# Rebalancing of the weight low-part work between Pool and Vector around the output projection, with small reorderings of Tensor-engine work

A Trainium2 kernel in raw Bass, reviewed for correctness before it was run.

## The reference

~~~python
import jax, jax.numpy as jnp
from jax import lax
import numpy as np
D_MODEL = 1024
BATCH = 1
SEQ = 512
DEPTH = 2
RMS_EPS = 1e-6
NEG_INF = -1e30
Q_BLOCK = 128
GLA_HEADS = 4
GLA_DK = 64
GLA_DV = 128
GLA_GATE_RANK = 16
GLA_TAU = 16.0
GLA_CHUNK = 64
DSA_HEADS = 4
DSA_HEAD_DIM = 64
IDX_HEADS = 8
IDX_DIM = 32
DSA_TOPK = 256
MLA_HEADS = 4
MLA_Q_RANK = 192
MLA_KV_RANK = 128
MLA_NOPE_DIM = 64
MLA_ROPE_DIM = 32
MLA_V_DIM = 64
MLA_QK_DIM = MLA_NOPE_DIM + MLA_ROPE_DIM
ROPE_THETA = 10000.0
D_FF = 4 * D_MODEL
GLA_WIDTH = GLA_HEADS * GLA_DV
DSA_WIDTH = DSA_HEADS * DSA_HEAD_DIM
MLA_WIDTH = MLA_HEADS * MLA_V_DIM
D_MIX = GLA_WIDTH + DSA_WIDTH + MLA_WIDTH
IN_SPLITS = (
    GLA_HEADS * GLA_DK,
    GLA_HEADS * GLA_DK,
    GLA_WIDTH,
    GLA_WIDTH,
    GLA_GATE_RANK,
    DSA_WIDTH,
    DSA_WIDTH,
    DSA_WIDTH,
    IDX_HEADS * IDX_DIM,
    IDX_DIM,
    IDX_HEADS,
    MLA_Q_RANK,
    MLA_KV_RANK,
    MLA_ROPE_DIM,
)
D_IN = sum(IN_SPLITS)
kernel_name = "hybrid_gla_dsa_mla_parallel_heads"
def rms_norm(x, gain):
    xf = x.astype(jnp.float32)
    y = xf * lax.rsqrt(jnp.mean(xf * xf, axis=-1, keepdims=True) + RMS_EPS)
    return (y * gain.astype(jnp.float32)).astype(x.dtype)
def rotary(x, pos):
    half = x.shape[-1] // 2
    inv_freq = ROPE_THETA ** (-jnp.arange(half, dtype=jnp.float32) / half)
    ang = pos.astype(jnp.float32)[:, None] * inv_freq[None, :]
    cos = jnp.cos(ang)[None, :, None, :]
    sin = jnp.sin(ang)[None, :, None, :]
    xf = x.astype(jnp.float32)
    x1, x2 = xf[..., :half], xf[..., half:]
    return jnp.concatenate([x1 * cos - x2 * sin, x2 * cos + x1 * sin], axis=-1).astype(x.dtype)
def split_columns(proj):
    outs, start = [], 0
    for width in IN_SPLITS:
        outs.append(proj[..., start:start + width])
        start += width
    return outs
def gla_chunked(q, k, v, log_a):
    B, S, H, DK = q.shape
    DV = v.shape[-1]
    C = GLA_CHUNK
    N = S // C
    def chunks(t):
        return t.astype(jnp.float32).reshape(B, N, C, H, t.shape[-1]).transpose(0, 1, 3, 2, 4)
    qc = chunks(q) * (DK ** -0.5)
    kc, vc, gc = chunks(k), chunks(v), chunks(log_a)
    b = jnp.cumsum(gc, axis=3)
    b_end = b[:, :, :, -1:, :]
    q_dec = qc * jnp.exp(b)
    k_inv = kc * jnp.exp(-b)
    causal = jnp.tril(jnp.ones((C, C), dtype=bool))
    scores = jnp.where(causal, jnp.einsum('bnhcd,bnhsd->bnhcs', q_dec, k_inv), 0.0)
    o_intra = jnp.einsum('bnhcs,bnhsv->bnhcv', scores, vc)
    k_end = kc * jnp.exp(b_end - b)
    state_inc = jnp.einsum('bnhcd,bnhcv->bnhdv', k_end, vc)
    chunk_decay = jnp.exp(b_end[:, :, :, 0, :])
    def step(state, inp):
        dec, inc = inp
        return dec[..., None] * state + inc, state
    init = jnp.zeros((B, H, DK, DV), jnp.float32)
    _, s_prev = lax.scan(step, init, (jnp.moveaxis(chunk_decay, 1, 0), jnp.moveaxis(state_inc, 1, 0)))
    s_prev = jnp.moveaxis(s_prev, 0, 1)
    o = o_intra + jnp.einsum('bnhcd,bnhdv->bnhcv', q_dec, s_prev)
    return o.transpose(0, 1, 3, 2, 4).reshape(B, S, H, DV)
def to_blocks(t, nb):
    return jnp.moveaxis(t.reshape((t.shape[0], nb, Q_BLOCK) + t.shape[2:]), 1, 0)
def dsa_attention(q, k, v, iq, ik, iw):
    B, S, H, Dh = q.shape
    L = k.shape[1]
    top_k = min(DSA_TOPK, L // 4)
    nb = S // Q_BLOCK
    key_pos = jnp.arange(L)
    starts = jnp.arange(nb) * Q_BLOCK
    gather = jax.vmap(lambda table, idx: table[idx])
    scale = Dh ** -0.5
    def one_block(args):
        qb, iqb, iwb, t0 = args
        q_pos = t0 + jnp.arange(Q_BLOCK)
        rel = jax.nn.relu(jnp.einsum('bqhd,bsd->bqhs', iqb, ik))
        score = jnp.einsum('bqhs,bqh->bqs', rel, iwb).astype(jnp.float32)
        visible = key_pos[None, :] <= q_pos[:, None]
        score = jnp.where(visible[None], score, NEG_INF)
        _, idx = lax.top_k(score, top_k)
        valid = idx <= q_pos[None, :, None]
        k_sel = gather(k, idx)
        v_sel = gather(v, idx)
        logits = jnp.einsum('bqhd,bqkhd->bqhk', qb, k_sel).astype(jnp.float32) * scale
        logits = jnp.where(valid[:, :, None, :], logits, NEG_INF)
        p = jax.nn.softmax(logits, axis=-1).astype(v.dtype)
        return jnp.einsum('bqhk,bqkhd->bqhd', p, v_sel)
    out = lax.map(one_block, (to_blocks(q, nb), to_blocks(iq, nb), to_blocks(iw, nb), starts))
    return jnp.moveaxis(out, 0, 1).reshape(B, S, H, Dh)
def causal_block_attention(q, k, v):
    B, S, H, Dq = q.shape
    Dv = v.shape[-1]
    L = k.shape[1]
    nb = S // Q_BLOCK
    key_pos = jnp.arange(L)
    starts = jnp.arange(nb) * Q_BLOCK
    scale = Dq ** -0.5
    def one_block(args):
        qb, t0 = args
        q_pos = t0 + jnp.arange(Q_BLOCK)
        logits = jnp.einsum('bqhd,bshd->bhqs', qb, k).astype(jnp.float32) * scale
        visible = key_pos[None, :] <= q_pos[:, None]
        logits = jnp.where(visible[None, None], logits, NEG_INF)
        p = jax.nn.softmax(logits, axis=-1).astype(v.dtype)
        return jnp.einsum('bhqs,bshd->bqhd', p, v)
    out = lax.map(one_block, (to_blocks(q, nb), starts))
    return jnp.moveaxis(out, 0, 1).reshape(B, S, H, Dv)
def token_mix(h, pos, w_in, gla_gate_up, gla_gate_bias, gla_out_norm,
              dsa_q_norm, dsa_k_norm, dsa_out_norm,
              mla_q_latent_norm, mla_kv_latent_norm, mla_w_uq, mla_w_ukv,
              mla_q_norm, mla_k_norm, mla_out_norm, w_out):
    B, S, _ = h.shape
    proj = h @ w_in
    (g_q, g_k, g_v, g_gate, g_lr, d_q, d_k, d_v,
     i_q, i_k, i_w, m_cq, m_ckv, m_kr) = split_columns(proj)
    def heads(t, n):
        return t.reshape(B, S, n, t.shape[-1] // n)
    log_a = jax.nn.log_sigmoid((g_lr @ gla_gate_up + gla_gate_bias).astype(jnp.float32)) / GLA_TAU
    o_gla = gla_chunked(heads(g_q, GLA_HEADS), heads(g_k, GLA_HEADS),
                        heads(g_v, GLA_HEADS), heads(log_a, GLA_HEADS)).astype(h.dtype)
    o_gla = rms_norm(o_gla, gla_out_norm).reshape(B, S, GLA_WIDTH) * jax.nn.silu(g_gate)
    q_d = rms_norm(heads(d_q, DSA_HEADS), dsa_q_norm)
    k_d = rms_norm(heads(d_k, DSA_HEADS), dsa_k_norm)
    v_d = heads(d_v, DSA_HEADS)
    idx_w = i_w * ((IDX_HEADS * IDX_DIM) ** -0.5)
    o_dsa = dsa_attention(q_d, k_d, v_d, heads(i_q, IDX_HEADS), i_k, idx_w)
    o_dsa = rms_norm(o_dsa, dsa_out_norm).reshape(B, S, DSA_WIDTH)
    q_m = heads(rms_norm(m_cq, mla_q_latent_norm) @ mla_w_uq, MLA_HEADS)
    kv_m = heads(rms_norm(m_ckv, mla_kv_latent_norm) @ mla_w_ukv, MLA_HEADS)
    k_nope, v_m = kv_m[..., :MLA_NOPE_DIM], kv_m[..., MLA_NOPE_DIM:]
    k_rope = jnp.broadcast_to(m_kr[:, :, None, :], (B, S, MLA_HEADS, MLA_ROPE_DIM))
    q_m = rms_norm(q_m, mla_q_norm)
    k_m = rms_norm(jnp.concatenate([k_nope, k_rope], axis=-1), mla_k_norm)
    q_m = jnp.concatenate([q_m[..., :MLA_NOPE_DIM], rotary(q_m[..., MLA_NOPE_DIM:], pos)], axis=-1)
    k_m = jnp.concatenate([k_m[..., :MLA_NOPE_DIM], rotary(k_m[..., MLA_NOPE_DIM:], pos)], axis=-1)
    o_mla = causal_block_attention(q_m, k_m, v_m)
    o_mla = rms_norm(o_mla, mla_out_norm).reshape(B, S, MLA_WIDTH)
    return jnp.concatenate([o_gla, o_dsa, o_mla], axis=-1) @ w_out
def squared_relu_mlp(h, w_up, w_down):
    return jnp.square(jax.nn.relu(h @ w_up)) @ w_down
def setup_inputs(seed: int = 0) -> dict:
    key = jax.random.key(seed)
    ks = jax.random.split(key, 24)
    f32 = jnp.float32
    def dense(k, shape, fan_in, scale=1.0):
        return jax.random.normal(k, shape, f32) * (scale * fan_in ** -0.5)
    def gain(k, shape):
        return 1.0 + 0.02 * jax.random.normal(k, shape, f32)
    res_scale = (2 * DEPTH) ** -0.5
    return {
        "x": jax.random.normal(ks[0], (BATCH, SEQ, D_MODEL), f32),
        "attn_norm": gain(ks[1], (DEPTH, D_MODEL)),
        "w_in": dense(ks[2], (DEPTH, D_MODEL, D_IN), D_MODEL),
        "gla_gate_up": dense(ks[3], (DEPTH, GLA_GATE_RANK, GLA_HEADS * GLA_DK), GLA_GATE_RANK),
        "gla_gate_bias": 0.1 * jax.random.normal(ks[4], (DEPTH, GLA_HEADS * GLA_DK), f32),
        "gla_out_norm": gain(ks[5], (DEPTH, GLA_HEADS, GLA_DV)),
        "dsa_q_norm": gain(ks[6], (DEPTH, DSA_HEAD_DIM)),
        "dsa_k_norm": gain(ks[7], (DEPTH, DSA_HEAD_DIM)),
        "dsa_out_norm": gain(ks[8], (DEPTH, DSA_HEADS, DSA_HEAD_DIM)),
        "mla_q_latent_norm": gain(ks[9], (DEPTH, MLA_Q_RANK)),
        "mla_kv_latent_norm": gain(ks[10], (DEPTH, MLA_KV_RANK)),
        "mla_w_uq": dense(ks[11], (DEPTH, MLA_Q_RANK, MLA_HEADS * MLA_QK_DIM), MLA_Q_RANK),
        "mla_w_ukv": dense(ks[12], (DEPTH, MLA_KV_RANK, MLA_HEADS * (MLA_NOPE_DIM + MLA_V_DIM)), MLA_KV_RANK),
        "mla_q_norm": gain(ks[13], (DEPTH, MLA_QK_DIM)),
        "mla_k_norm": gain(ks[14], (DEPTH, MLA_QK_DIM)),
        "mla_out_norm": gain(ks[15], (DEPTH, MLA_HEADS, MLA_V_DIM)),
        "w_out": dense(ks[16], (DEPTH, D_MIX, D_MODEL), D_MIX, res_scale),
        "mlp_norm": gain(ks[17], (DEPTH, D_MODEL)),
        "w_up": dense(ks[18], (DEPTH, D_MODEL, D_FF), D_MODEL),
        "w_down": dense(ks[19], (DEPTH, D_FF, D_MODEL), D_FF, res_scale),
    }
def reference(x, attn_norm, w_in, gla_gate_up, gla_gate_bias, gla_out_norm,
              dsa_q_norm, dsa_k_norm, dsa_out_norm,
              mla_q_latent_norm, mla_kv_latent_norm, mla_w_uq, mla_w_ukv,
              mla_q_norm, mla_k_norm, mla_out_norm, w_out,
              mlp_norm, w_up, w_down):
    pos = jnp.arange(x.shape[1], dtype=jnp.int32)
    for l in range(DEPTH):
        h = rms_norm(x, attn_norm[l])
        x = x + token_mix(h, pos, w_in[l], gla_gate_up[l], gla_gate_bias[l], gla_out_norm[l],
                          dsa_q_norm[l], dsa_k_norm[l], dsa_out_norm[l],
                          mla_q_latent_norm[l], mla_kv_latent_norm[l], mla_w_uq[l], mla_w_ukv[l],
                          mla_q_norm[l], mla_k_norm[l], mla_out_norm[l], w_out[l])
        h = rms_norm(x, mlp_norm[l])
        x = x + squared_relu_mlp(h, w_up[l], w_down[l])
    return x
_drawn_inputs = setup_inputs
def setup_inputs(seed=0):
    import zlib
    import numpy as np
    out = dict(_drawn_inputs(seed))
    spreads = {}
    factors = {'gla_gate_bias': 3.843,
     'gla_out_norm': 6.698,
     'dsa_q_norm': 6.673,
     'dsa_k_norm': 6.726,
     'dsa_out_norm': 6.32,
     'mla_q_latent_norm': 7.266,
     'mla_kv_latent_norm': 4.711,
     'mla_q_norm': 6.879,
     'mla_k_norm': 7.346,
     'mla_out_norm': 5.911,
     'mlp_norm': 3.119}
    for name, (base, spread) in spreads.items():
        noise = np.random.default_rng([zlib.crc32(name.encode()), seed]).standard_normal(out[name].shape)
        drawn = base * np.exp(spread * noise) if base else spread * noise
        out[name] = __import__('jax').numpy.asarray(drawn.astype(out[name].dtype))
    for name, factor in factors.items():
        out[name] = (out[name] * factor).astype(out[name].dtype)
    return out
~~~

## The kernel before

This version passed the check below.

Parts that the change does not touch are left out, as marked.

~~~python
from contextlib import ExitStack
import numpy as np
import concourse.bass as bass
from concourse import mybir
F32 = mybir.dt.float32
F32R = mybir.dt.float32r
ALU = mybir.AluOpType
ACT = mybir.ActivationFunctionType
P = 128
T = 512
D = 1024
KB = D // P
TB = T // P
DEPTH = 2
D_FF = 4096
EPS = 1e-6
NEG = -1e30
TAKEN = -3e38
GLA_H, GLA_DK, GLA_DV, RANK, TAU, CHUNK = 4, 64, 128, 16, 16.0, 64
H, DH = 4, 64
IDX_H, IDX_D = 8, 32
MIXED = [0, 1, 6, 7, 2, 3, 4, 5]
MIX_OF = [("gla", 0), ("gla", 1), ("out", 0), ("out", 1), ("gla", 2), ("gla", 3), ("out", 2), ("out", 3), ("out", 4)]
TOPK = min(256, T // 4)
SEL_AT = {1: 0, 2: 2 * P, 3: 5 * P, 4: 9 * P}
Q_RANK, KV_RANK, NOPE, ROPE = 192, 128, 64, 32
QK = NOPE + ROPE
NCHUNK = T // CHUNK
_WIDTHS = [256, 256, 512, 512, RANK, 256, 256, 256, IDX_H * IDX_D, IDX_D, IDX_H, Q_RANK, KV_RANK, ROPE]
_C = np.concatenate([[0], np.cumsum(_WIDTHS)]).tolist()
GQ, GK, GV, GG, GLR, DQ, DK, DV, IQ, IK, IW, CQ, CKV, KR, D_IN = _C
UNITS = ["iq0", "iq1", "small", "dv", "dv", "dv", "cq", "ckv", "dq0", "dq1", "dk0", "dk1",
         "gq0", "gq1", "gk0", "gk1", "gg0", "gg1", "gg2", "gg3", "gv", "gv", "gv", "gv"]
N_IN = len(UNITS)
N_OUT = KB
GROUPS = D_FF // (8 * P)
N_MLP = GROUPS * 16
N_UNIT = N_IN + N_OUT + N_MLP
AHEAD = 2
WARM = 16
POOL_LOW = range(6, N_IN)
DVW = H * DH + IDX_H + RANK
DV_BLOCKS = [(0, 3), (3, 6), (6, 8)]
G_ATTN, G_MLP, G_BIAS, G_GLA, G_DQ, G_DK, G_DSA, G_QLAT, G_KVLAT, G_MQ, G_MK, G_MLA, G_MKN = (
    0, 8, 16, 18, 22, 23, 24, 26, 28, 29, 30, 31, 33)
W_GATE = 40
W_UQ = W_GATE + 256
W_UK = W_UQ + 2 * H * P
W_UV = W_UK + H * NOPE
N_PAR = W_UV + H * DH
C_ID = 0
C_BLK = C_ID + P
C_ROT = C_BLK + P
C_EPS = C_ROT + ROPE
C_GM = C_EPS + 1
C_CAUSAL = C_GM + P
C_SCAN = C_CAUSAL + T
C_COS = C_SCAN + T
N_CONST = C_COS + T
class Sem:
    def __init__(self, ctx, nc, name, per, start=0):
        self.sem = ctx.enter_context(nc.semaphore(name))
        self.per, self.start = per, start
    def at(self, layer, k):
        return self.sem, layer * self.per + (self.start + k + 1)
N_ATT = 2 * H * TB
LEAD, LAG, PLANES = 3, 2, 4
PAIR = 2 * TB
SCORE_SLOT = {2: 1}
OUT_SLOT = {1: 0, 6: 1}
STAT_SLOT = {j + 2 + half: 2 * pr + half for j, pr in OUT_SLOT.items() for half in range(2)}
CHOSEN_SLOT = {2: 1, 4: 2, 5: 3}
GATE_SLOT = {6: 0, 7: 1, 27: 2, 28: 3}
N_MLA = H * TB
TURNING = [f"lg{j}" for j in range(LEAD)]
for _j in range(N_MLA):
    TURNING += [f"lg{_j + LEAD}"] if _j + LEAD < N_MLA else []
    TURNING += [f"gs{2 * SCORE_SLOT[_j] + i}" for i in range(2)] if _j in SCORE_SLOT else []
    TURNING += [f"gst{STAT_SLOT[_j]}"] if _j in STAT_SLOT else []
PAIR_LEAD = 4
TAIL = []
for _j in range(N_MLA - PAIR_LEAD, N_ATT):
    if _j % 2 == 0 and _j + PAIR_LEAD < N_ATT:
        TAIL += [(f"lg{i}", (3, 7, 2, 6)[i % 4]) for i in (_j + PAIR_LEAD, _j + PAIR_LEAD + 1)]
    if _j % PAIR == LAG + 3:
        TAIL += [(f"aost{_j // PAIR - 1}", 6)]
TAIL += [("aost3", 7), ("aost4", 3)]
LATE, SOON = slice(0, P), slice(P, T)
def part_of(j):
    pr, r = divmod(j % N_MLA, 2 * TB)
    qb, hp = divmod(r, 2)
    return pr, (TB - 1 - qb if j >= N_ATT - PAIR else qb), hp
USES = (
    [("iq0", 0), ("iq1", 1), ("small", 2), ("xstat", 3), ("rcol", 3),
     ("dv0", 4), ("dv1", 5), ("dv2", 6), ("dv3", 7), ("cq", 1), ("glr", 6)]
    + [(f"rel{i}", 2 + i % 4) for i in range(3 * IDX_H)]
    + [("ckv", 0), ("gz0", 6), ("gz1", 7), ("dq0", 1), ("cqst", 6), ("ckvst", 7)]
# ... lines 98 to 112 left out
NO_FILL = ("ao0", "ao1", "ao2", "ao3", "ao4")
class Banks:
    def __init__(self, ctx, nc):
# ... lines 116 to 120 left out
        self.t = [ctx.enter_context(nc.psum_tensor(f"bank{b}", [P, T], F32)) for b in range(8)]
        self.fill = [ctx.enter_context(nc.semaphore(f"bank{b}_filled")) for b in range(8)]
        self.free = [ctx.enter_context(nc.semaphore(f"bank{b}_freed")) for b in range(8)]
# ... lines 124 to 138 left out
NORMS = (["cqst", "ckvst", "dqst0", "mqst0", "dqst1", "mqst1", "dkst0", "mqst2", "dkst1", "mqst3"]
         + ["mkst0", "mkst1"] + [f"gst{h}" for h in range(GLA_H)]
         + [f"aost{b}" for b in range(5)])
N_NORM = len(NORMS)
VEC_LINKS = 400
ACT_LINKS = 2
def build_trunk(nc, x_in, stream, params, consts, out):
    with ExitStack() as ctx:
        base = nc.sbuf_base if isinstance(nc.sbuf_base, int) else nc.sbuf_base()
        slab = ctx.enter_context(nc.sbuf_tensor("slab", [P, 207 * 256], F32))
# ... lines 149 to 230 left out
        B = Banks(ctx, nc)
        def S(name, per=1, start=0):
            return Sem(ctx, nc, name, per, start)
        x_loaded = [ctx.enter_context(nc.semaphore(f"x_loaded{d}")) for d in range(KB)]
        half_loaded = ctx.enter_context(nc.semaphore("half_loaded"))
        const_loaded = ctx.enter_context(nc.semaphore("const_loaded"))
        gains_loaded = ctx.enter_context(nc.semaphore("gains_loaded"))
        par_loaded = ctx.enter_context(nc.semaphore("par_loaded"))
        raw_loaded = [ctx.enter_context(nc.semaphore(f"raw_loaded{i}")) for i in range(2)]
        out_stored = ctx.enter_context(nc.semaphore("out_stored"))
        half_high = S("half_high", 0)
        half_low = S("half_low", 0)
        hi_ready = S("hi_ready", N_UNIT)
        lo_ready = S("lo_ready", N_UNIT, start=2)
        token_spent = S("token_spent", 5)
        x_ready = S("x_ready", 8 * GROUPS, start=8)
# ... lines 247 to 251 left out
        last_added = ctx.enter_context(nc.semaphore("last_added"))
# ... lines 253 to 287 left out
        def unit_done(l, u):
            if u >= N_IN:
                return B.filled(l, f"out{u - N_IN}")
            if UNITS[u] == "dv":
                return B.filled(l, "dv3") if u == 5 else token_spent.at(l, u - 3)
# ... lines 293 to 295 left out
        passed = ctx.enter_context(nc.semaphore("passed"))
# ... lines 297 to 302 left out
        REL = [(qb, h) for qb in (3, 2, 1) for h in range(IDX_H)]
# ... lines 304 to 306 left out
        def _(sp):
# ... lines 308 to 312 left out
            with sp.Fori(1, DEPTH * N_UNIT // 2) as i:
                for s in range(2):
                    sp.wait_ge(lo_ready.sem, 2 * i + (s + 1))
                    sp.dma_start(raw[:, s], stream[2 * i + s]).then_inc(raw_loaded[s], 16)
            for d in range(KB):
# ... lines 318 to 324 left out
        def _(pool):
# ... lines 326 to 340 left out
            for l in range(DEPTH):
# ... lines 342 to 349 left out
                pool.memset(gqp[:], 0.0).then_inc(zeroed.sem, 1)
                pool.wait_ge(*lo_ready.at(l, POOL_LOW[0] + AHEAD - 1))
                for u in POOL_LOW:
                    pool.wait_ge(*hi_ready.at(l, u + AHEAD))
                    pool.tensor_tensor(wl[:, u % 2], raw[:, u % 2], wh[:, u % 2], ALU.subtract)\
                        .then_inc(lo_ready.sem, 1)
                    if u == 19:
                        pool.wait_ge(*B.filled(l, "mv1"))
# ... lines 358 to 379 left out
        def _(pe):
            def weights_ready(l, u):
                pe.wait_ge(*lo_ready.at(l, u))
            def n_block(k):
                return slice(k * P, (k + 1) * P)
            def feature_unit(l, u, name, act_h, act_l, order=range(KB), before=None):
                s = u % 2
                if (l, u) != (0, 0):
# ... lines 388 to 391 left out
                for n, k in enumerate(order):
                    if before is not None:
                        before(k)
                    wk_h, wk_l = wh[:, s, n_block(k)], wl[:, s, n_block(k)]
                    last = n == len(order) - 1
# ... lines 397 to 435 left out
            for l in range(DEPTH):
                def x_part(k):
# ... lines 438 to 443 left out
                    pe.wait_ge(*xl_ready.at(l, k))
                def unit(u, before=None):
                    feature_unit(l, u, UNITS[u], xgh, xgl, before=before)
                def total(name, half):
                    pe.wait_ge(*sq_summed.at(l, half * KB + KB - 1))
# ... lines 449 to 483 left out
                        tb = 2 * i + j
                        m = pe.matmul(B[name][:, j * 256:(j + 1) * 256], ckvn[:, tb * P:(tb + 1) * P], vcols,
                                      start=True, stop=True)
                    m.then_inc(*B.on_fill(name))
                pe.wait_ge(*dn_freed[0].at(l, -1))
                alone(pe)
                unit(0, before=x_part)
                pe.wait_ge(*dn_freed[1].at(l, -1))
                alone(pe)
                unit(1)
                unit(2)
                total("xstat", 0)
                def column_factor():
                    pe.wait_ge(*rb_ready.at(l, 0))
                    pe.wait_ge(*B.vacant(l, "rcol"))
                    for tb in range(TB):
                        m = pe.transpose(B["rcol"][:, tb * P:(tb + 1) * P], rb[:, tb * P:(tb + 1) * P], ident)
                    m.then_inc(*B.on_fill("rcol"))
                token_units(l, 3, DV_BLOCKS, DVW, "dv", between=column_factor)
                pe.wait_ge(*B.freed(l, "iq1"))
                pe.wait_ge(*ik_ready.at(l, 3))
                def relevance(g):
                    for i in range(4 * g, 4 * g + 4):
                        pe.wait_ge(*B.vacant(l, f"rel{i}"))
                    for i in range(4 * g, 4 * g + 4):
                        qb, h = REL[i]
                        n = (qb + 1) * P
                        r = slice(32 * (h % 4), 32 * (h % 4) + 32)
                        pe.matmul(B[f"rel{i}"][:, 0:n], iqT[r, h // 4, qb * P:(qb + 1) * P], ikr[r, 0:n],
                                  start=True, stop=True).then_inc(*B.on_fill(f"rel{i}"))
                def midway(g):
                    return lambda k: relevance(g) if k == KB // 2 else None
                unit(6, before=midway(0))
                pe.wait_ge(*B.freed(l, "dv1"))
                pe.wait_ge(*B.freed(l, "dv3"))
                pe.wait_ge(*B.vacant(l, "glr"))
                for tb in range(TB):
                    m = pe.transpose(B["glr"][0:RANK, tb * P:(tb + 1) * P],
                                     dvt[:, tb, DVW - RANK:DVW], ident)
                m.then_inc(*B.on_fill("glr"))
                relevance(1)
                unit(7, before=midway(2))
                pe.wait_ge(*B.freed(l, "glr"))
                for pr in range(2):
                    pe.wait_ge(*B.vacant(l, f"gz{pr}"))
                    pe.matmul(B[f"gz{pr}"][:], par[:, W_GATE + pr * P:W_GATE + (pr + 1) * P], glrs[:],
                              start=True, stop=True).then_inc(*B.on_fill(f"gz{pr}"))
                relevance(3)
                unit(8, before=midway(4))
                pe.wait_ge(*nsq_ready.at(l, 0))
                pe.wait_ge(*B.vacant(l, "cqst"))
                pe.wait_ge(*rows_ready.at(0, 4))
                pe.matmul(B["cqst"][:], ones[:], sqb[:, 0], start=True, stop=False)
                pe.matmul(B["cqst"][:], low_rows[:], lnb[:], start=False, stop=True)\
                    .then_inc(*B.on_fill("cqst"))
                stat(l, "ckvst", ones[:], sq_of("ckvst"))
                unit(9, before=midway(5))
                stat(l, "dqst0", blk, sq_of("dqst0"))
                mla_q(0)
                unit(10)
                mla_q_stat(0)
                stat(l, "dqst1", blk, sq_of("dqst1"))
                mla_q(1)
                unit(11)
                mla_q_stat(1)
                stat(l, "dkst0", blk, sq_of("dkst0"))
                mla_q(2)
                unit(12)
                mla_q_stat(2)
                stat(l, "dkst1", blk, sq_of("dkst1"))
                mla_q(3)
                unit(13)
                mla_q_stat(3)
                pe.wait_ge(*krg_ready.at(l, 0))
                pe.wait_ge(*B.vacant(l, "krot"))
                alone(pe)
                pe.matmul(B["krot"][QK:P], con[64:QK, C_ROT:C_ROT + ROPE], kT[64:QK, 2],
                          start=True, stop=True, tile_position=(64, QK)).then_inc(*B.on_fill("krot"))
                mla_k(0)
                unit(14)
                mla_k_stat(0)
                mla_k(1)
                unit(15)
                mla_k_stat(1)
                mla_v(0)
                unit(16)
                mla_v(1)
                unit(17)
                unit(18)
                for pr in range(2):
                    pe.wait_ge(*kend_ready.at(l, pr))
                    pe.wait_ge(*B.vacant(l, f"ketr{pr}"))
                    for tb in range(TB):
                        m = pe.transpose(B[f"ketr{pr}"][:, tb * P:(tb + 1) * P],
                                         tf[:, pr, tb * P:(tb + 1) * P], ident)
                    m.then_inc(*B.on_fill(f"ketr{pr}"))
                unit(19)
                token_units(l, 20, [(0, 2), (2, 4), (4, 6), (6, 8)], GLA_H * GLA_DV, "gv")
                pe.wait_ge(*B.freed(l, "gq1"))
                pe.wait_ge(*B.freed(l, "gk1"))
                def gla_scores(pr):
                    for hp in range(2):
                        pe.wait_ge(*B.vacant(l, f"gs{2 * pr + hp}"))
                    alone(pe)
                    for c in range(NCHUNK):
                        r = slice(CHUNK * (c % 2), CHUNK * (c % 2) + CHUNK)
                        keys = slice(c * CHUNK, (c + 1) * CHUNK)
                        for hp in range(2):
                            h, k = 2 * pr + hp, slice(GLA_DK * hp, GLA_DK * hp + GLA_DK)
                            m = pe.matmul(B[f"gs{h}"][r, c // 2 * CHUNK:(c // 2 + 1) * CHUNK],
                                          kinv[k, pr, keys], gqp[k, h, keys], start=True, stop=True)
                            if c == NCHUNK - 1:
                                m.then_inc(*B.on_fill(f"gs{h}"))
# ... lines 597 to 661 left out
                FIRST_OUT = {N_ATT - 1: (0, 3), N_ATT: (3, 5)}
                def first_out(d, n0, n1):
                    s, name = (N_IN + d) % 2, f"out{d}"
                    if n0 == 0:
                        weights_ready(l, N_IN + d)
                        pe.wait_ge(*B.vacant(l, name))
                    for n in range(n0, n1):
                        k = MIXED[n]
                        pe.wait_ge(*mix_ready.at(l, n if n < KB - 1 else KB))
                        wk_h, wk_l = wh[:, s, n_block(k)], wl[:, s, n_block(k)]
                        pe.matmul(B[name][:], wk_l, xgh[:, k], start=(n == 0), stop=False)
                        pe.matmul(B[name][:], wk_h, xgh[:, k], start=False, stop=False)
                        m = pe.matmul(B[name][:], wk_h, xgl[:, k], start=False, stop=(n == KB - 1))
                    if n1 == KB:
                        m.then_inc(*B.on_fill(name))
                gla_scores(0)
                for j in range(LEAD):
                    logits(j)
                def increments(pr):
                    for half in range(2):
                        name = f"inc{pr}{half}"
                        pe.wait_ge(*B.vacant(l, name))
                        for c in range(4 * half, min(4 * half + 4, NCHUNK - 1)):
                            for hp in range(2):
                                h = 2 * pr + hp
                                m = pe.matmul(B[name][hp * 64:(hp + 1) * 64, (c % 4) * P:(c % 4 + 1) * P],
                                              ke[:, c % 2, c // 2, h * GLA_DK:(h + 1) * GLA_DK],
                                              gvt[:, c // 2, h * GLA_DV:(h + 1) * GLA_DV], start=True, stop=True)
                        m.then_inc(*B.on_fill(name))
                for tb in range(TB):
                    pe.wait_ge(*B.freed(l, f"gv{tb}"))
                pe.wait_ge(*B.freed(l, "ketr1"))
                increments(0)
                for j in range(N_ATT + LAG):
                    if j + LEAD < N_MLA:
                        logits(j + LEAD)
                    if j in SCORE_SLOT:
                        gla_scores(SCORE_SLOT[j])
                    if j < N_ATT:
                        turn(j)
                    if j == 0:
                        increments(1)
                    if j in STAT_SLOT:
                        h = STAT_SLOT[j]
                        stat(l, f"gst{h}", ones[:], sq_of(f"gst{h}"))
                    if j % PAIR == LAG + 3 and j > PAIR:
                        b = j // PAIR - 1
                        stat(l, f"aost{b}", blk, sq_of(f"aost{b}"))
                    if j in OUT_SLOT:
                        gla_out(OUT_SLOT[j])
                    if j >= LAG and (j - LAG) % 2 == 1:
                        weigh_pair(j - LAG - 1)
                    if j % 2 == 0 and N_MLA <= j + PAIR_LEAD < N_ATT:
                        logits_pair(j + PAIR_LEAD)
                    if j in FIRST_OUT:
                        first_out(0, *FIRST_OUT[j])
                stat(l, "aost3", blk, sq_of("aost3"), cols=SOON)
                first_out(0, 5, KB - 1)
                stat(l, "aost4", blk, sq_of("aost4"), cols=LATE)
                first_out(1, 0, 5)
                first_out(0, KB - 1, KB)
                first_out(1, 5, KB)
                for d in range(2, KB):
                    feature_unit(l, N_IN + d, f"out{d}", xgh, xgl, order=MIXED)
                def mlp_unit(s, waits, src_h, src_l, filled, before=None):
                    for w in waits:
                        pe.wait_ge(*w)
                    for k in range(KB):
                        if before is not None:
                            before(k)
                        pe.matmul(B.t[s][:], wl[:, s, n_block(k)], src_h[:, k], start=(k == 0), stop=False)
                        pe.matmul(B.t[s][:], wh[:, s, n_block(k)], src_h[:, k], start=False, stop=False)
                        m = pe.matmul(B.t[s][:], wh[:, s, n_block(k)], src_l[:, k], start=False, stop=(k == KB - 1))
                    m.then_inc(filled.sem, 1)
                def up_group(g, before=None):
                    with pe.Fori(0, 4) as p:
                        for s in range(2):
                            mlp_unit(s, [(lo_ready.sem, l * N_UNIT + g * 16 + p * 2 + (N_IN + N_OUT + s + 3)),
                                         (up_freed[s].sem, l * 16 + g * 4 + p + 1),
                                         (dn_freed[s].sem, l * 16 + g * 4 + 1)],
                                     xmh, xml, up_filled[s], before if s == 0 else None)
                def down_group(g):
                    def hidden_part(k):
                        if k == 0:
                            pe.wait_ge(hl_ready.sem, l * 32 + g * 8 + (KB - 2 + 2))
                        if k >= KB - 2:
                            pe.wait_ge(hl_ready.sem, l * 32 + g * 8 + (k + 3))
                    with pe.Fori(0, 4) as p:
                        for s in range(2):
                            mlp_unit(s, [(lo_ready.sem, l * N_UNIT + g * 16 + p * 2 + (N_IN + N_OUT + 8 + s + 3)),
                                         (up_freed[s].sem, l * 16 + g * 4 + 5),
                                         (dn_freed[s].sem, l * 16 + g * 4 + p + 1)],
                                     hh, hl, dn_filled[s], hidden_part if s == 0 else None)
                def gained_part(k):
                    if k == 0:
                        pe.wait_ge(*xl_ready.at(l, 2 * KB - 3))
                    if k >= KB - 2:
                        pe.wait_ge(*xl_ready.at(l, KB + k))
                alone(pe)
                up_group(0, gained_part)
                total("mstat", 1)
                alone(pe)
                down_group(0)
                with pe.Fori(1, GROUPS) as g:
                    up_group(g)
                    down_group(g)
        @block.scalar
        def _(act):
            act.dma_start(par[:, 0:W_GATE], params[0][:, 0:W_GATE]).then_inc(gains_loaded, 16)
            for d in (0, 1, 3, 5):
                act.dma_start(x[:, d], x_in[:, d]).then_inc(x_loaded[d], 16)
            act.wait_ge(*ones_ready.at(0, 0))
            def split(s, loads):
                act.wait_ge(raw_loaded[s], 16 * loads)
                act.activation(wh[:, s], raw[:, s], ACT.Copy).then_inc(hi_ready.sem, 1)
            act.preload_act_table_set("natural_log_exp_and_others")
            def gained_high(k, dst, g):
                act.activation(dst[:, k], x[:, k], ACT.Copy, scale=gain(g + k)).then_inc(xh_ready.sem, 1)
# ... lines 780 to 792 left out
            for k in range(KB):
                if k == 1:
                    act.wait_ge(raw_loaded[0], 16)
                    act.activation(wh[:, 0, T:2 * T], raw[:, 0, T:2 * T], ACT.Copy).then_inc(hi_ready.sem, 1)
                act.wait_ge(x_loaded[k], 16)
                gained_high(k, xgh, G_ATTN)
# ... lines 799 to 804 left out
            for l in range(DEPTH):
# ... lines 806 to 810 left out
                def next_unit(u):
                    act.wait_ge(*unit_done(l, u))
                    split(u % 2, l * (N_UNIT // 2) + ((u + AHEAD) // 2 + 1))
                def square(name, src, rows=slice(0, P), wait=None):
                    if wait is not None:
# ... lines 816 to 854 left out
                def tasks(u):
# ... lines 856 to 954 left out
                    if u == 22:
                        for tb in range(TB):
                            act.wait_ge(*B.filled(l, f"gv{tb}"))
                            act.activation(gvt[:, tb], B[f"gv{tb}"][:], ACT.Copy, scale=rcol[:, tb:tb + 1])\
                                .then_inc(*B.on_read(f"gv{tb}"))
                for u in range(N_IN):
                    if (l, u) != (0, 0):
                        next_unit(u)
# ... lines 963 to 1014 left out
                for d in range(KB):
                    next_unit(N_IN + d)
                    act.wait_ge(*B.freed(l, f"out{d}"))
                    gained(l, 1, d, xmh, G_MLP)
# ... lines 1019 to 1035 left out
                if not final:
                    act.wait_ge(par_loaded, 16 * l + 32)
                for d in range(KB - AHEAD if final else KB):
                    p, s = divmod(d, 2)
                    act.wait_ge(dn_filled[s].sem, l * 16 + (GROUPS - 1) * 4 + p + 1)
# ... lines 1041 to 1045 left out
        def _(vec):
            for sem in (lo_ready, xl_ready, nrs_ready, nrs_used, weighed, hl_ready, *up_freed, *dn_freed):
                vec.sem_inc(sem.sem, sem.start)
            for freed in B.free:
# ... lines 1050 to 1054 left out
            vec.memset(turn_rows[QK:P], 0.0).then_inc(rows_ready.sem, 1)
            def low_part(s, hi_wait):
                vec.wait_ge(*hi_wait)
                vec.tensor_tensor(wl[:, s], raw[:, s], wh[:, s], ALU.subtract).then_inc(lo_ready.sem, 1)
            def low_half(part, hi_wait, done):
                vec.wait_ge(*hi_wait)
# ... lines 1061 to 1076 left out
            for k in range(KB):
                if k == 1:
                    low_half(slice(T, 2 * T), hi_ready.at(0, 0), lo_ready)
                vec.wait_ge(x_loaded[k], 16)
                gained_low(0, 0, k, xgh, xgl, G_ATTN)
            low_part(1, hi_ready.at(0, 1))
            for k in range(4):
                sum_square(k)
            low_part(0, hi_ready.at(0, 2))
            for k in range(4, KB):
                sum_square(k)
            for l in range(DEPTH):
# ... lines 1089 to 1278 left out
                done = 0
                for u in range(N_IN):
                    if u not in POOL_LOW and (l, u) != (0, 0):
                        low_part(u % 2, hi_ready.at(l, u + AHEAD))
                    evacuations(u)
                    select_steps(done, per_slot.get(u, 0))
# ... lines 1285 to 1332 left out
                    vec.sem_inc(mixf_ready.sem, 1)
                    vec.sem_inc(nrs_used.sem, 1)
                def mask_max(j):
                    qb = part_of(j)[1]
                    n = (qb + 1) * P
                    scale = (QK if j < N_MLA else DH) ** -0.5
                    mask = scores_of(qb) if j >= N_MLA and qb >= 1 else causal(qb)
                    vec.wait_ge(*B.filled(l, f"lg{j}"))
                    if j >= PLANES:
                        vec.wait_ge(*B.filled(l, f"pt{j - PLANES}"))
                    alone(vec)
                    vec.tensor_tensor_reduce(probs(j, n), B[f"lg{j}"][:, 0:n], mask, -scale, 3.4e38,
                                             ALU.add, ALU.min, nb[:, j:j + 1]).then_inc(*B.on_read(f"lg{j}"))
                def normalise(j):
                    n = (part_of(j)[1] + 1) * P
                    vec.wait_ge(*p_ready.at(l, j))
                    link(vec.reciprocal(rinv[:, j:j + 1], rsum[:, j:j + 1]))
                    vec.tensor_scalar(probs(j, n), probs(j, n), rinv[:, j:j + 1], None, ALU.mult)\
                        .then_inc(pn_ready.sem, 1)
                def out_mix(b):
                    mix(b, f"aost{b}", f"ao{b}", (G_MLA if b < 2 else G_DSA) + b % 2)
                for j in range(LEAD):
                    mask_max(j)
                def states(pr, half):
                    name = f"inc{pr}{half}"
                    vec.wait_ge(*B.filled(l, name))
                    for c in range(4 * half, min(4 * half + 4, NCHUNK - 1)):
                        inc = B[name][:, (c % 4) * P:(c % 4 + 1) * P]
                        if c == 0:
                            op = vec.tensor_copy(st[:, 1, pr], inc)
                        else:
                            op = vec.scalar_tensor_tensor(st[:, c + 1, pr], st[:, c, pr],
                                                          e1[:, pr, c * CHUNK + CHUNK - 1:c * CHUNK + CHUNK], inc,
                                                          ALU.mult, ALU.add)
                        if c % 4 == 3 or c == NCHUNK - 2:
                            op.then_inc(*B.on_read(name))
                            vec.wait_ge(*B.freed(l, name))
                        else:
                            link(op)
                normalise(0)
                states(0, 0)
                masked_scores(1)
                states(0, 1)
                masked_scores(0)
                for j in range(N_ATT):
                    if j + 1 < N_ATT:
                        normalise(j + 1)
                    if j - 1 in SCORE_SLOT:
                        for h in range(2 * SCORE_SLOT[j - 1], 2 * SCORE_SLOT[j - 1] + 2):
                            masked_scores(h)
                    if j + LEAD < N_ATT:
                        mask_max(j + LEAD)
                    if j < 2:
                        states(1, j)
                    if j in CHOSEN_SLOT:
                        chosen(CHOSEN_SLOT[j])
                    if j - 1 in STAT_SLOT:
                        mix_half(STAT_SLOT[j - 1])
                    if j in GATE_SLOT:
                        gate(GATE_SLOT[j])
                    if j - 2 in GATE_SLOT:
                        mix_low("gla", GATE_SLOT[j - 2])
                    if j % PAIR == LAG + 5 and j > PAIR:
                        out_mix(j // PAIR - 1)
                    if j % PAIR == 1 and j > 2 * PAIR:
                        mix_low("out", j // PAIR - 2)
                mix_low("out", 2)
                mix_last(3, "aost3", "ao3", SOON)
                mix_low("out", 3, SOON)
                mix_last(4, "aost4", "ao4", LATE)
                mix_low("out", 4, LATE)
                vec.wait_ge(*lo_ready.at(l, N_IN + AHEAD - 1))
                for d in range(KB):
                    low_part(d % 2, hi_ready.at(l, N_IN + d + AHEAD))
                    vec.wait_ge(*B.filled(l, f"out{d}"))
                    vec.tensor_tensor(x[:, d], x[:, d], B[f"out{d}"][:], ALU.add).then_inc(*B.on_read(f"out{d}"))
                    gained_low(l, 1, d, xmh, xml, G_MLP)
                def hidden_group(g):
                    with vec.Fori(0, 4) as p:
                        for s in range(2):
                            vec.wait_ge(hh_ready.sem, l * 32 + g * 8 + p * 2 + (s + 1))
                            vec.tensor_tensor(sqb[:, s], tf[:, s], tf[:, s], ALU.mult).then_inc(hid_ready.sem, 1)
                            vec.wait_ge(hid_ready.sem, l * 32 + g * 8 + p * 2 + (s + 1))
                            vec.tensor_tensor(hl[:, p * 2 + s], sqb[:, s], hh[:, p * 2 + s], ALU.subtract)\
                                .then_inc(hl_ready.sem, 1)
                            low_part(s, (hi_ready.sem, l * N_UNIT + g * 16 + p * 2 + (N_IN + N_OUT + AHEAD + 1 + s)))
                def share(g, p, s, lows=True):
                    vec.wait_ge(dn_filled[s].sem, l * 16 + g * 4 + p + 1)
                    vec.wait_ge(x_ready.sem, l * 32 + g * 8 + p * 2 + (7 + s))
                    vec.tensor_tensor(rsb[:, s], B.t[s][:], rb[:], ALU.mult).then_inc(dn_freed[s].sem, 1)
                    if lows:
                        low_part(s, (hi_ready.sem, l * N_UNIT + g * 16 + p * 2 + (N_IN + N_OUT + 8 + AHEAD + 1 + s)))
                vec.wait_ge(*sq_summed.at(l, 2 * KB - 1))
                alone(vec)
                hidden_group(0)
                vec.wait_ge(*B.filled(l, "mstat"))
                vec.tensor_scalar(rb[:], B["mstat"][:], 1.0 / D, EPS, ALU.mult, ALU.add).then_inc(*B.on_read("mstat"))
                vec.wait_ge(*B.freed(l, "mstat"))
                vec.reciprocal(rb[:], rb[:]).then_inc(rb_ready.sem, 1)
                vec.wait_ge(*rb_ready.at(l, 1))
                alone(vec)
                with vec.Fori(0, 4) as p:
                    for s in range(2):
                        share(0, p, s)
                with vec.Fori(1, GROUPS - 1) as g:
                    hidden_group(g)
                    with vec.Fori(0, 4) as p:
                        for s in range(2):
                            share(g, p, s)
                hidden_group(GROUPS - 1)
                if l < DEPTH - 1:
                    vec.wait_ge(par_loaded, 16 * l + 32)
                    for d in range(KB):
                        share(GROUPS - 1, d // 2, d % 2)
                        if d >= 1:
                            gained_low(l + 1, 0, d - 1, xgh, xgl, G_ATTN)
                    gained_low(l + 1, 0, KB - 1, xgh, xgl, G_ATTN)
                else:
                    for d in range(KB):
                        share(GROUPS - 1, d // 2, d % 2, lows=d < KB - AHEAD)
                    vec.wait_ge(*dn_freed[1].at(l, GROUPS * 4 - 1))
                    vec.tensor_tensor(x[:, KB - 1], x[:, KB - 1], rsb[:, 1], ALU.add).then_inc(last_added, 1)
                assert links[0] <= VEC_LINKS
                vec.sem_inc(vec_chain.sem, VEC_LINKS - links[0])
def weight_stream(w_in, w_out, w_up, w_down):
    cols = {"iq": IQ, "dq": DQ, "dk": DK, "gq": GQ, "gk": GK, "gg": GG}
    def blocks(w, rows, columns):
        part = w[rows[0]:rows[1]][:, columns]
        return part.reshape(-1, P, part.shape[1]).transpose(1, 0, 2).reshape(P, -1)
    stream = np.zeros((DEPTH * N_UNIT, P, 1024), w_in.dtype)
    for l in range(DEPTH):
        n = l * N_UNIT
        token = 0
        for u, name in enumerate(UNITS):
# ... lines 1467 to 1482 left out
            stream[n + u, :, :part.shape[1]] = part
        n += N_IN
        for d in range(KB):
            stream[n + d] = blocks(w_out[l], (0, D), np.r_[d * P:(d + 1) * P])
# ... lines 1487 to 1541 left out
def kernel(**inputs):
# ... lines 1543 to 1552 left out
    args = [nc.dram_tensor(n, v.shape, F32, kind="ExternalInput").ap() for n, v in arrays.items()]
    out = nc.dram_tensor("out_y", (P, KB, T), F32, kind="ExternalOutput").ap()
# ... lines 1555 to 1559 left out
~~~

## The change

The change takes the low half of the second output-projection weight unit off Pool's list and lets Vector compute it inside the attention loop, where Vector has a free slot. A wait on Pool's last unit goes in front of it, so the wait that stood before the output loop is dropped. On the Tensor engine, the last index-score group is issued before unit 9 instead of in its middle. The second output block is cut after three blocks instead of five, so that the first output block finishes earlier.

~~~diff
--- before.py
+++ after.py
@@ -37,9 +37,9 @@
 N_MLP = GROUPS * 16
 N_UNIT = N_IN + N_OUT + N_MLP
 AHEAD = 2
 WARM = 16
-POOL_LOW = range(6, N_IN)
+POOL_LOW = range(6, N_IN - 1)
 DVW = H * DH + IDX_H + RANK
 DV_BLOCKS = [(0, 3), (3, 6), (6, 8)]
 G_ATTN, G_MLP, G_BIAS, G_GLA, G_DQ, G_DK, G_DSA, G_QLAT, G_KVLAT, G_MQ, G_MK, G_MLA, G_MKN = (
     0, 8, 16, 18, 22, 23, 24, 26, 28, 29, 30, 31, 33)
@@ -536,9 +536,10 @@
                 pe.matmul(B["cqst"][:], ones[:], sqb[:, 0], start=True, stop=False)
                 pe.matmul(B["cqst"][:], low_rows[:], lnb[:], start=False, stop=True)\
                     .then_inc(*B.on_fill("cqst"))
                 stat(l, "ckvst", ones[:], sq_of("ckvst"))
-                unit(9, before=midway(5))
+                relevance(5)
+                unit(9)
                 stat(l, "dqst0", blk, sq_of("dqst0"))
                 mla_q(0)
                 unit(10)
                 mla_q_stat(0)
@@ -717,11 +718,11 @@
                         first_out(0, *FIRST_OUT[j])
                 stat(l, "aost3", blk, sq_of("aost3"), cols=SOON)
                 first_out(0, 5, KB - 1)
                 stat(l, "aost4", blk, sq_of("aost4"), cols=LATE)
-                first_out(1, 0, 5)
+                first_out(1, 0, 3)
                 first_out(0, KB - 1, KB)
-                first_out(1, 5, KB)
+                first_out(1, 3, KB)
                 for d in range(2, KB):
                     feature_unit(l, N_IN + d, f"out{d}", xgh, xgl, order=MIXED)
                 def mlp_unit(s, waits, src_h, src_l, filled, before=None):
                     for w in waits:
@@ -1385,8 +1386,11 @@
                     if j < 2:
                         states(1, j)
                     if j in CHOSEN_SLOT:
                         chosen(CHOSEN_SLOT[j])
+                    if j == 14:
+                        vec.wait_ge(*lo_ready.at(l, N_IN))
+                        low_part(1, hi_ready.at(l, N_IN + 1))
                     if j - 1 in STAT_SLOT:
                         mix_half(STAT_SLOT[j - 1])
                     if j in GATE_SLOT:
                         gate(GATE_SLOT[j])
@@ -1400,9 +1404,8 @@
                 mix_last(3, "aost3", "ao3", SOON)
                 mix_low("out", 3, SOON)
                 mix_last(4, "aost4", "ao4", LATE)
                 mix_low("out", 4, LATE)
-                vec.wait_ge(*lo_ready.at(l, N_IN + AHEAD - 1))
                 for d in range(KB):
                     low_part(d % 2, hi_ready.at(l, N_IN + d + AHEAD))
                     vec.wait_ge(*B.filled(l, f"out{d}"))
                     vec.tensor_tensor(x[:, d], x[:, d], B[f"out{d}"][:], ALU.add).then_inc(*B.on_read(f"out{d}"))
~~~

## The check

The check is the build for the chip, then a run in the instruction-level simulator with its race detector on. The run must end, and the outputs must be finite and agree with the reference within bounds. The ways it can end:

A. it passes
B. a data race: two accesses to the same memory (SBUF, PSUM or DRAM) that nothing orders, a PSUM bank conflict among them
C. a semaphore race: a wait that different increments can meet, or an increment or clear that is not ordered with a wait and can change what the wait sees
D. deadlock or hang: instructions wait on each other for ever, whether the build finds the cycle, the simulator stops, or the run times out
E. NaN or inf turns up in an output or on the way
F. wrong values: finite, but they differ from the reference by more than the check allows
G. a read of memory that was never written or still holds another tile's data, or an access out of bounds
H. the build refuses the kernel: no space, an operand or instruction that the hardware rules do not allow, or a check of the builder such as low-precision accumulation
I. the chip stops the program with an error

## The review, before the run

**Who produces each low part (least trusted place).** `POOL_LOW` is now `range(6, 23)`, so Pool's `for u in POOL_LOW` makes units 8 to 24. Unit 25 is meant to come from the new Vector code at `j == 14`: `low_part(1, hi_ready.at(l, N_IN + 1))`.

`POOL_LOW` has another reader. Vector's input loop, which the diff leaves alone, says `if u not in POOL_LOW and (l, u) != (0, 0): low_part(u % 2, hi_ready.at(l, u + AHEAD))`. At u = 23 this condition was false and is now true. The call becomes `low_part(1, hi_ready.at(l, 25))`, the same call as at `j == 14`. Unit 25 is therefore produced twice per layer, and `lo_ready` gets `N_UNIT + 1` increments per layer.

**Counts on `lo_ready`, layer 0.** The seed is 2, and after units 0 to 23 the value is 26. Two increments follow:
- Pool, u = 22 (unit 24), after `hi_ready` of unit 24.
- Vector, u = 23 (unit 25), after `hi_ready` of unit 25.

Scalar's `next_unit(23)` waits for PE to finish unit 23. That needs Pool only through u = 21. No shown wait makes Vector's increment follow Pool's u = 22 increment. The Trainium skill's architecture page says engines run in parallel and synchronise only through semaphores, so either increment may be the 27th.

**Waits that see the ambiguity.**
- SP waits `2 * i + (s + 1)`; for unit 26 that is 27. The wait should mean that Pool has read `raw[:, 0]`, but Vector's increment can meet it. The DMA may then overwrite `raw[:, 0]` under Pool.
- The new `vec.wait_ge(*lo_ready.at(l, N_IN))` is also 27, and Vector's own earlier increment can help meet it.
- PE's `weights_ready(l, 24)` is 27 too.

The old code kept the handover ordered: Pool waits for Vector's last unit before starting, and Vector waited for Pool's last before unit 26. The u = 23 call has no such wait.

**Data consequences later.** At 28, SP loads unit 27 into `raw[:, 1]`. At `j == 14` Vector reads `raw[:, 1]` again, and `hi_ready` of unit 25 does not order that read with the DMA. If the load has landed, `wl[:, 1]` becomes raw of unit 27 minus high of unit 25. The extra increment makes 29, which is exactly `weights_ready(l, 26)` and also SP's threshold for unit 28. `raw[:, 0]` can then be reloaded too soon. Data races and wrong values follow if nothing stops the run earlier.

**Dropped wait before the output loop.** With a single producer of unit 25 this would be sound, since Vector makes unit 25 itself after waiting for Pool's unit 24. The duplicate breaks that premise.

**`relevance(5)` before `unit(9)`.** Rel 20 to 23 use banks 2 to 5, and each bank's fill order is unchanged. The evacuations it needs could not depend on unit 9 before either, because unit 9 signals only at its end. Safe.

**`first_out` split.** Blocks 0 to 2, then 3 to 7, cover all eight once. `start` stays at n = 0 and `stop` at n = 7. Finishing out0 in between uses another bank. Safe.

**Hang.** Surplus increments release `wait_ge` waits early and cannot starve them. Vector at u = 23 now waits for PE's unit 23. No shown line makes that unit need Vector's u = 23 evacuations.

**Shapes, dtypes, space.** No new buffer, operand form or dtype appears. `low_part` is the existing instruction, and the chain link count is untouched.

**Order of failure.** The two unordered increments and SP's wait for 27 come at the end of the input units. The unordered second read of `raw[:, 1]` comes only at `j == 14`. A detector that checks semaphores should speak first. If it tolerates the 27/28 swap, the data race on `raw` is next.

Chances: A 4%, B 22%, C 63%, D 4%, E 1%, F 4%, G 1%, H 1%, I 0%.

Forecast: C

## The result

The version failed with a semaphore race.

~~~text
SemaphoreRace: DVE (I-6406) increments semaphore 134:lo_ready from 27 to 28 and is not ordered after SP (I-8355)'s wait for it >= 27, which can be met by Pool (I-210) (incremented it to 27) and also by this update: on hardware the wait may pass after either.
~~~

## The repair

A later version passed the same check. Against the failing version:

~~~diff
--- before.py
+++ after.py
@@ -32,19 +32,19 @@
 UNITS = ["iq0", "iq1", "small", "dv", "dv", "dv", "cq", "ckv", "dq0", "dq1", "dk0", "dk1",
          "gq0", "gq1", "gk0", "gk1", "gg0", "gg1", "gg2", "gg3", "gv", "gv", "gv", "gv"]
 N_IN = len(UNITS)
 N_OUT = KB
 GROUPS = D_FF // (8 * P)
 N_MLP = GROUPS * 16
 N_UNIT = N_IN + N_OUT + N_MLP
 AHEAD = 2
 WARM = 16
-POOL_LOW = range(6, N_IN - 1)
+POOL_LOW = range(6, N_IN)
 DVW = H * DH + IDX_H + RANK
 DV_BLOCKS = [(0, 3), (3, 6), (6, 8)]
 G_ATTN, G_MLP, G_BIAS, G_GLA, G_DQ, G_DK, G_DSA, G_QLAT, G_KVLAT, G_MQ, G_MK, G_MLA, G_MKN = (
     0, 8, 16, 18, 22, 23, 24, 26, 28, 29, 30, 31, 33)
 W_GATE = 40
 W_UQ = W_GATE + 256
 W_UK = W_UQ + 2 * H * P
 W_UV = W_UK + H * NOPE
 N_PAR = W_UV + H * DH
@@ -1364,53 +1364,51 @@
                         else:
                             op = vec.scalar_tensor_tensor(st[:, c + 1, pr], st[:, c, pr],
                                                           e1[:, pr, c * CHUNK + CHUNK - 1:c * CHUNK + CHUNK], inc,
                                                           ALU.mult, ALU.add)
                         if c % 4 == 3 or c == NCHUNK - 2:
                             op.then_inc(*B.on_read(name))
                             vec.wait_ge(*B.freed(l, name))
                         else:
                             link(op)
+                states(0, 0)
                 normalise(0)
-                states(0, 0)
                 masked_scores(1)
                 states(0, 1)
                 masked_scores(0)
                 for j in range(N_ATT):
                     if j + 1 < N_ATT:
                         normalise(j + 1)
                     if j - 1 in SCORE_SLOT:
                         for h in range(2 * SCORE_SLOT[j - 1], 2 * SCORE_SLOT[j - 1] + 2):
                             masked_scores(h)
                     if j + LEAD < N_ATT:
                         mask_max(j + LEAD)
                     if j < 2:
                         states(1, j)
                     if j in CHOSEN_SLOT:
                         chosen(CHOSEN_SLOT[j])
-                    if j == 14:
-                        vec.wait_ge(*lo_ready.at(l, N_IN))
-                        low_part(1, hi_ready.at(l, N_IN + 1))
                     if j - 1 in STAT_SLOT:
                         mix_half(STAT_SLOT[j - 1])
                     if j in GATE_SLOT:
                         gate(GATE_SLOT[j])
                     if j - 2 in GATE_SLOT:
                         mix_low("gla", GATE_SLOT[j - 2])
                     if j % PAIR == LAG + 5 and j > PAIR:
                         out_mix(j // PAIR - 1)
                     if j % PAIR == 1 and j > 2 * PAIR:
                         mix_low("out", j // PAIR - 2)
                 mix_low("out", 2)
                 mix_last(3, "aost3", "ao3", SOON)
                 mix_low("out", 3, SOON)
                 mix_last(4, "aost4", "ao4", LATE)
                 mix_low("out", 4, LATE)
+                vec.wait_ge(*lo_ready.at(l, N_IN + AHEAD - 1))
                 for d in range(KB):
                     low_part(d % 2, hi_ready.at(l, N_IN + d + AHEAD))
                     vec.wait_ge(*B.filled(l, f"out{d}"))
                     vec.tensor_tensor(x[:, d], x[:, d], B[f"out{d}"][:], ALU.add).then_inc(*B.on_read(f"out{d}"))
                     gained_low(l, 1, d, xmh, xml, G_MLP)
                 def hidden_group(g):
                     with vec.Fori(0, 4) as p:
                         for s in range(2):
                             vec.wait_ge(hh_ready.sem, l * 32 + g * 8 + p * 2 + (s + 1))
~~~

## Which parts matter

Each of these was run through the same check:

- the repair without its part at lines 1373 to 1374 (from `normalise(0)`) of the failing version: passed the check
- the repair without its part at lines 1408 to 1408 (from `for d in range(KB):`) of the failing version: passed the check
- only the part of the repair at lines 41 to 41 (from `POOL_LOW = range(6, N_IN - 1)`) of the failing version: failed with a data race ("RaceCondition: Single-core race (core 0) / READ(raw_52) without proper synchronization with prior op WRITE(raw_52) that updates raw_loaded1 to 224, but this READ only waited on raw_loaded1 >= 208. The prior op is SDMA packets on HWDGE queue of SP (qSPDynamicHW) engines 0,1,2,3,4,5,6,7,8,9,10,11,12,13,14,15 (#32 on engine 0). / Prior Instruction I-136 :  SP DMACopy out=[dt.float32@raw_52_set+1024:[[2048, 128], [1, 1024]], R64[SP_bcreg0_lo:SP_bcreg0_hi]] in=[dt.float32@in_stream_set:R[SP_tmp_134][[1024, 128], [1, 1024]], R64[SP_bcreg0_lo:SP_bcreg0_hi]] que")
- the repair without its part at lines 1390 to 1392 (from `if j == 14:`) of the failing version: failed with a data race ("RaceCondition: Single-core race (core 0) / READ(raw_52) without proper synchronization with prior op WRITE(raw_52) that updates raw_loaded1 to 224, but this READ only waited on raw_loaded1 >= 208. The prior op is SDMA packets on HWDGE queue of SP (qSPDynamicHW) engines 0,1,2,3,4,5,6,7,8,9,10,11,12,13,14,15 (#32 on engine 0). / Prior Instruction I-136 :  SP DMACopy out=[dt.float32@raw_52_set+1024:[[2048, 128], [1, 1024]], R64[SP_bcreg0_lo:SP_bcreg0_hi]] in=[dt.float32@in_stream_set:R[SP_tmp_134][[1024, 128], [1, 1024]], R64[SP_bcreg0_lo:SP_bcreg0_hi]] que")
- only the part of the repair at lines 1373 to 1374 (from `normalise(0)`) of the failing version: failed with a semaphore race, as before
- only the part of the repair at lines 1390 to 1392 (from `if j == 14:`) of the failing version: failed with a semaphore race, as before

## Why

**The fault.** The change sets `POOL_LOW = range(6, N_IN - 1)`, so Pool's last trip is u = 22, which makes unit 24. Vector's input loop, which the diff leaves alone, reads the same constant: `if u not in POOL_LOW and (l, u) != (0, 0):`. At u = 23 that test is now true, and Vector runs `low_part(u % 2, hi_ready.at(l, u + AHEAD))`. This makes unit 25, before the new call at `j == 14` makes it again.

**The message by count, layer 0.**
- `lo_ready` starts at 2, so unit k brings it to k + 3. Unit 24 is 27 and unit 25 is 28.
- SP's wait for 27 is `2 * i + (s + 1)` with i = 13, s = 0, the load of unit 26 into `raw[:, 0]`. It should mean that Pool has finished reading unit 24 there.
- Pool's increment to 27 is its u = 22 trip.
- Vector's increment from 27 to 28 must be the u = 23 call. Were it the later `j == 14` call, the u = 23 call would already have taken a step, and Pool's step to 27 leaves no room for it.

The u = 23 call waits only for `hi_ready` of unit 25. No shown line orders it after Pool's unit 24 or after SP's wait, so either engine may supply the 27th count. PE's `weights_ready(l, 24)` waits for 27 as well.

**The surplus count is not the cause of this message.** With only the `j == 14` block removed, unit 25 has one producer and the total is right, yet the semaphore race stays.

**The second fault.** With only `POOL_LOW` restored, the `j == 14` call is the duplicate, and the run fails with a data race. Slot 1's thirteenth load is unit 25 (13 × 16 = 208) and its fourteenth is unit 27 (224). `hi_ready` of unit 25 covers 208 only. The first making of unit 25 lets SP load unit 27 into `raw[:, 1]`, and the `j == 14` call reads that buffer again. The repair without the block's removal fails in the same way even with the old wait back, so that wait does not cure it.

**What cures it.** Two parts are needed. Restoring `POOL_LOW = range(6, N_IN)` lets Pool make units 24 and 25 in order and makes the u = 23 test false again. Removing the `j == 14` block leaves one producer. This removes the cause, at the price of giving up the offload.

**What does not matter.**
- Swapping `states(0, 0)` and `normalise(0)`: the repair passes without it.
- The restored `vec.wait_ge(*lo_ready.at(l, N_IN + AHEAD - 1))`: the repair passes without it. The code shows an order that already covers it. `first_out(1, 0, 3)` waits for unit 25's low part before `first_out(0, KB - 1, KB)` fills out0. Scalar waits for out0 before it makes the high part of unit 26, and Vector waits for that high part.
- `relevance(5)` and the new `first_out` cut remain in the passing version.

**Not settled.** The repair without its `POOL_LOW` part was not run; that this part is needed rests on the code and on the run with only the `j == 14` block removed. The two needed parts alone, without both others, were not run. Keeping the offload by also excluding u = 23 from Vector's input loop was not run. No run shows output values.

## On a chip

By the code it could do harm on a chip: if Vector's count came first, SP could overwrite `raw[:, 0]` under Pool and PE could read `wl[:, 0]` early, since engines are ordered only by semaphores (the Trainium skill's architecture page). The second making of unit 25 at `j == 14` would read `raw[:, 1]` after SP was free to load unit 27, and PE uses that `wl[:, 1]` only after the attention loop, so wrong values are likely. No run on a chip, and no output value, is shown.

## The review in hindsight

The review was right in cause and letter. The deciding step was to look for every user of the changed constant: "`POOL_LOW` has another reader." From there it evaluated the unchanged condition at u = 23, counted to 27 and 28, and matched 27 to SP's load of unit 26, the wait the tool names. Its second prediction, that the `j == 14` call reads `raw[:, 1]` unordered against the load of unit 27, is what the two partial repairs that restored `POOL_LOW` but kept that call reported.

One step was incomplete. On the dropped wait it argued soundness only from Vector being the single producer of unit 25, and said "The duplicate breaks that premise." The repair without that wait passed even with Pool producing unit 25. The reason was in the code: `first_out(1, 0, 3)` waits for unit 25 before out0 can be filled, and out0 gates the high part of unit 26. This did not affect the forecast.

## What to carry to other kernels

When a change moves work between engines by editing a shared constant, find every place that reads the constant and evaluate it at the moved index; here an unchanged `not in POOL_LOW` test handed the same unit to Vector in its input loop as well. When two engines increment one counting semaphore and some wait is for a count in between, check at each handover that a wait, or a chain of waits through other engines, orders the second engine's increment after the first's; a correct total is not enough, as the run with only the `j == 14` block removed shows. Where a unit is still produced twice, check the buffer it is read from too, because the second read can race with the next load.
